# A change to a kernel

A Trainium2 kernel in Tile. Each change is traced through the code before it is run; then its result is given, and at the end why.

## The inputs

From the reference program:

~~~python
D_MODEL = 1024
BATCH = 1
SEQ = 256
DEPTH = 4
N_MIXERS = 3
HEAD_DIM = 64
RMS_EPS = 1e-6
NSA_HEADS = 16
NSA_GROUPS = 4
NSA_REP = NSA_HEADS // NSA_GROUPS
NSA_KV = NSA_GROUPS * HEAD_DIM
CMP_BLOCK = 32
CMP_STRIDE = 16
CMP_HIDDEN = 256
SLC_BLOCK = 64
SLC_TOPK = 16
WINDOW = 512
WIN_QBLOCK = 128
NSA_Q_CHUNK = 64
NSA_IN = NSA_HEADS * HEAD_DIM + 6 * NSA_KV + 3 * NSA_HEADS
NSA_SPLITS = [NSA_HEADS * HEAD_DIM + i * NSA_KV for i in range(7)]
MOBA_HEADS = 16
MOBA_BLOCK = 256
MOBA_TOPK = 3
MOBA_Q_CHUNK = 32
CONV_WIDTH = 3
D_FF = -(-8 * D_MODEL // (3 * 256)) * 256
kernel_name = "hybrid_nsa_moba_shortconv_trunk"
_drawn_inputs = setup_inputs
def setup_inputs(seed: int = 0) -> dict:
    key = jax.random.key(seed)
    ks = jax.random.split(key, 20)
    f32 = jnp.float32
    n_a = (DEPTH + 2) // 3
    n_b = (DEPTH + 1) // 3
    n_c = DEPTH // 3
    def w(k, shape, fan_in):
        return jax.random.normal(k, shape, f32) * (fan_in ** -0.5)
    def gain(k, shape):
        return 1.0 + 0.02 * jax.random.normal(k, shape, f32)
    return {
        "x": jax.random.normal(ks[0], (BATCH, SEQ, D_MODEL), f32),
        "norm_mix": gain(ks[1], (DEPTH, D_MODEL)),
        "norm_ffn": gain(ks[2], (DEPTH, D_MODEL)),
        "norm_final": gain(ks[3], (D_MODEL,)),
        "ffn_w_gate": w(ks[4], (DEPTH, D_MODEL, D_FF), D_MODEL),
        "ffn_w_up": w(ks[5], (DEPTH, D_MODEL, D_FF), D_MODEL),
        "ffn_w_down": w(ks[6], (DEPTH, D_FF, D_MODEL), D_FF),
        "nsa_w_in": w(ks[7], (n_a, D_MODEL, NSA_IN), D_MODEL),
        "nsa_w_out": w(ks[8], (n_a, NSA_HEADS * HEAD_DIM, D_MODEL), NSA_HEADS * HEAD_DIM),
        "nsa_cmp_pos_k": 0.1 * jax.random.normal(ks[9], (n_a, CMP_BLOCK, HEAD_DIM), f32),
        "nsa_cmp_pos_v": 0.1 * jax.random.normal(ks[10], (n_a, CMP_BLOCK, HEAD_DIM), f32),
        "nsa_cmp_k_w1": w(ks[11], (n_a, CMP_BLOCK * HEAD_DIM, CMP_HIDDEN), CMP_BLOCK * HEAD_DIM),
        "nsa_cmp_k_w2": w(ks[12], (n_a, CMP_HIDDEN, HEAD_DIM), CMP_HIDDEN),
        "nsa_cmp_v_w1": w(ks[13], (n_a, CMP_BLOCK * HEAD_DIM, CMP_HIDDEN), CMP_BLOCK * HEAD_DIM),
        "nsa_cmp_v_w2": w(ks[14], (n_a, CMP_HIDDEN, HEAD_DIM), CMP_HIDDEN),
        "moba_w_in": w(ks[15], (n_b, D_MODEL, 3 * MOBA_HEADS * HEAD_DIM), D_MODEL),
        "moba_w_out": w(ks[16], (n_b, MOBA_HEADS * HEAD_DIM, D_MODEL), MOBA_HEADS * HEAD_DIM),
        "conv_w_in": w(ks[17], (n_c, D_MODEL, 3 * D_MODEL), D_MODEL),
        "conv_w": w(ks[18], (n_c, CONV_WIDTH, D_MODEL), CONV_WIDTH),
        "conv_w_out": w(ks[19], (n_c, D_MODEL, D_MODEL), D_MODEL),
    }
def setup_inputs(seed=0):
    import zlib
    import numpy as np
    out = dict(_drawn_inputs(seed))
    spreads = {}
    factors = {'norm_final': 3.001, 'nsa_cmp_pos_k': 6.399}
    for name, (base, spread) in spreads.items():
        noise = np.random.default_rng([zlib.crc32(name.encode()), seed]).standard_normal(out[name].shape)
        drawn = base * np.exp(spread * noise) if base else spread * noise
        out[name] = __import__('jax').numpy.asarray(drawn.astype(out[name].dtype))
    for name, factor in factors.items():
        out[name] = (out[name] * factor).astype(out[name].dtype)
    return out
~~~

## The kernel

This version passes the check below.

~~~python
from contextlib import ExitStack
import numpy as np
import concourse.bass as bass
import concourse.tile as tile
from concourse import mybir
from concourse.masks import make_identity
F32 = mybir.dt.float32
F32R = mybir.dt.float32r
AF = mybir.ActivationFunctionType
OP = mybir.AluOpType
AX = mybir.AxisListType
PSUM = bass.MemoryType.PSUM
P = 128
D = 1024
S = 256
KT = D // P
NT = S // P
DFF = 2816
FT = DFF // P
DH = 64
EPS = 1e-6
QSCALE = 0.125
NEG = -3.0e38
PART = 8
LAYERS = range(4)
AHEAD = 5
RAW_BUFS = 4
W_BUFS = 5
PR_BUFS = 4
FF_BUFS = 24
ROW_BUFS = 7
PT_BUFS = 5
PS_BUFS = {"A": 4, "B": 3, "C": 1}
NSA_ORDER = ("A K0 q K3 F q F K1 F q F E G K2 q C c0 s D q s T t0 V q s T P q P s T P q T s "
             "c1 s P T t1 s P T s P T P T P").split()
MOBA_ORDER = ("V0 k k V1 q q k k s s q q T s k q s P T k T P q s P T q q P T k s T k s P s P T T P P").split()
LO = {"V": "vp", "q": "vp", "nsa_out": "p", "moba_out": "vvvp", "G": "vvp", "K": "vp", "A": "vp", "moba_q": "p", "moba_V": "vp", "moba_k": "vvvp"}
HI = {"q": "aav", "A": "aav", "G": "aav", "K": "av", "nsa_out": "a", "moba_out": "v", "moba_k": "avv", "moba_V": "aav", "moba_q": "avv", "V": "a"}
OUT_BANKS = "AAAB"
CMP_BANK = "B"
GELU = "vector"
CONE = "vector"
NPAIR = 8
NCMP = 15
TANH_C = 0.7978845608028654
class Kernel:
    def __init__(self, ctx, tc, ap):
        self.tc, self.nc, self.ap = tc, tc.nc, ap
        self.const = ctx.enter_context(tc.tile_pool(name="const", bufs=1))
        self.wp = ctx.enter_context(tc.tile_pool(name="wp", bufs=3))
        self.work = ctx.enter_context(tc.tile_pool(name="work", bufs=2))
        self.ps = ctx.enter_context(tc.tile_pool(name="ps", bufs=2, space=PSUM))
        self.pos = 0
        self.raw = {}
        self.parts = {}
        self.nblk = ap["w"].shape[0]
        self.names = [step for step, name, _, c in stream()
                      for _ in range(len(c) // P * (FT if name == "ffn_w_down" else 4 if step == "F" else KT))][::PART]
        self.n = 0
    def uid(self, s):
        self.n += 1
        return f"{s}_{self.n}"
    def sb(self, shape, tag, dt=F32, bufs=2):
        return self.work.tile(shape, dt, tag=tag, name=self.uid(tag), bufs=bufs)
    def ff(self, shape, dt=F32R):
        return self.work.tile(shape, dt, tag="ff", name=self.uid("ff"), bufs=FF_BUFS)
    def row(self):
        return self.sb([P, S], "row", bufs=ROW_BUFS)
    def bank(self, tag):
        return self.ps.tile([P, 512], F32, tag=tag, name=self.uid("ps" + tag), bufs=PS_BUFS[tag])
    def load_part(self, q, cut=1):
        t = self.wp.tile([P, PART * P], F32, tag="raw", name=f"raw{q}", bufs=RAW_BUFS)
        n = PART * P // cut
        for i in range(cut):
            self.nc.sync.dma_start(t[:, i * n:(i + 1) * n], self.ap["w"][q, :, i * n:(i + 1) * n])
        self.raw[q] = t
    def split_part(self, q):
        nc = self.nc
        if self.names[q] == "F":
            t = self.wp.tile([P, PART * P], F32, tag="whi", name=f"wf{q}", bufs=W_BUFS)
            nc.sync.dma_start(t, self.ap["w"][q])
            self.parts[q] = (t, t)
            return
        if q not in self.raw:
            self.load_part(q)
        src = self.raw.pop(q)
        hi = self.wp.tile([P, PART * P], F32R, tag="whi", name=f"whi{q}", bufs=W_BUFS)
        lo = self.wp.tile([P, PART * P], F32R, tag="wlo", name=f"wlo{q}", bufs=W_BUFS)
        lo_eng, hi_eng = (e.get(self.names[q], d) for e, d in ((LO, "v"), (HI, "a")))
        eng = {"p": nc.gpsimd, "v": nc.vector}[lo_eng[q % len(lo_eng)]]
        copy = {"a": nc.scalar.copy, "v": nc.vector.tensor_copy}[hi_eng[q % len(hi_eng)]]
        n = PART * P // (2 if q < 4 else 1)
        for o in range(0, PART * P, n):
            c = slice(o, o + n)
            copy(hi[:, c], src[:, c])
            eng.tensor_tensor(out=lo[:, c], in0=src[:, c], in1=hi[:, c].bitcast(F32), op=OP.subtract)
        self.parts[q] = (hi, lo)
    def take(self, n=1):
        q, o = divmod(self.pos, PART)
        assert o + n <= PART
        for x in range(q, min(q + AHEAD, self.nblk)):
            if x not in self.parts:
                self.split_part(x)
        self.pos += n
        hi, lo = self.parts[q]
        return hi[:, o * P:(o + n) * P], lo[:, o * P:(o + n) * P]
    def mm3(self, out, wt, act, first, last):
        mm = self.nc.tensor.matmul
        mm(out, wt[0], act[0], start=first, stop=False)
        mm(out, wt[0], act[1], start=False, stop=False)
        mm(out, wt[1], act[0], start=False, stop=last)
    def group(self, outs, acts):
        n = len(acts)
        for k, a in enumerate(acts):
            if k == n - 1 and self.sums is None:
                self.rms_sums()
            for o in outs:
                self.mm3(o, self.take(), (a[:, 0, :], a[:, 1, :]), k == 0, k == n - 1)
    def split(self, dst, src):
        self.nc.scalar.copy(dst[:, 0], src)
        self.nc.vector.tensor_tensor(out=dst[:, 1], in0=src, in1=dst[:, 0].bitcast(F32), op=OP.subtract)
    def prep(self, k, norm):
        nc = self.nc
        h = self.h[k]
        g = self.gain[:, norm, k:k + 1]
        if k == 0:
            self.at = [None] * KT
            self.scaled_rows = []
            self.ssq = None
        if norm < 8:
            a = self.work.tile([P, 2, S], F32R, tag="at", name=self.uid("at"), bufs=8)
            nc.vector.tensor_scalar(a[:, 0, :], h, g, None, op0=OP.mult)
            nc.vector.scalar_tensor_tensor(a[:, 1, :], h, g, a[:, 0, :].bitcast(F32), op0=OP.mult, op1=OP.subtract)
            self.at[k] = a
        else:
            hg = self.row()
            nc.vector.tensor_scalar(hg, h, g, None, op0=OP.mult)
            self.scaled_rows.append(hg)
        if k == 0:
            self.ssq = self.sb([P, S], "ssq", bufs=1)
            nc.scalar.activation(self.ssq, h, AF.Square)
            return
        sq = self.row()
        nc.scalar.activation(sq, h, AF.Square)
        if k < KT - 1:
            nc.gpsimd.tensor_tensor(out=self.ssq, in0=self.ssq, in1=sq, op=OP.add)
        else:
            self.sq = sq
    def turn_rows(self, k):
        if k == 0:
            self.turned = [[self.bank(c) for _ in range(NT)] for c in "AB"]
        for t in range(NT):
            c = slice(k % 4 * P, (k % 4 + 1) * P)
            self.nc.tensor.transpose(self.turned[k // 4][t][:, c], self.scaled_rows[k][:, t * P:(t + 1) * P],
                                     self.ident)
    def rms_sums(self):
        nc = self.nc
        pt = self.sums = self.bank("C" if self.norm == 8 else "B")
        for t in range(NT):
            c = slice(t * P, (t + 1) * P)
            nc.tensor.matmul(pt[:, t:t + 1], self.ssq[:, c], self.ones, start=True, stop=False)
            nc.tensor.matmul(pt[:, t:t + 1], self.sq[:, c], self.ones, start=False, stop=True)
    def rms_tokens(self):
        nc = self.nc
        v = self.sb([P, NT], "var")
        nc.vector.tensor_scalar(v, self.sums[:, :NT], 1.0 / D, EPS, op0=OP.mult, op1=OP.add)
        self.rstd = self.sb([P, NT], "rstd")
        nc.gpsimd.tensor_tensor(out=self.rstd, in0=v, in1=self.mhalf, op=OP.pow)
    def rms_rows(self):
        nc = self.nc
        pb = self.bank("B")
        for t in range(NT):
            nc.tensor.transpose(pb[:, t * P:(t + 1) * P], self.rstd[:, t:t + 1].to_broadcast([P, P]), self.ident)
        self.rb = self.sb([P, S], "rb", bufs=1)
        nc.vector.tensor_copy(self.rb, pb[:, :S])
    def begin(self, norm):
        self.norm, self.sums, self.rstd, self.rb = norm, None, None, None
        self.late = []
        return self.at
    def project(self, puts, at):
        ps = [self.bank("AABB"[i])[:, :S] for i in range(len(puts))]
        self.group(ps, at)
        self.late += zip(puts, ps)
        if self.rstd is None:
            self.rms_tokens()
            return
        if self.rb is None:
            self.rms_rows()
        for put, p in self.late:
            put(p)
        self.late = []
    def out_proj(self, acts, norm):
        m = 0
        for n in (4, 1, 1, 1, 1):
            ps = [self.bank(OUT_BANKS[i])[:, :S] for i in range(n)]
            self.group(ps, acts)
            for i, p in enumerate(ps):
                h = self.h[m + i]
                self.nc.vector.tensor_tensor(out=h, in0=p, in1=h, op=OP.add)
            for i in range(n):
                self.prep(m + i, norm)
            if norm == 8:
                for k in range(max(m - 4, 0), m + n - 4):
                    self.turn_rows(k)
            m += n
    def ffn(self, norm):
        nc = self.nc
        hs, at = [], self.begin(norm)
        def act(gu):
            sg, hf = self.row(), self.row()
            nc.scalar.activation(sg, gu[:, 0, :], AF.Silu)
            nc.vector.tensor_tensor(out=hf, in0=sg, in1=gu[:, 1, :], op=OP.mult)
            h2 = self.ff([P, 2, S])
            self.split(h2, hf)
            hs.append(h2)
        def products():
            p = self.bank("A").rearrange("p (a s) -> p a s", a=2)
            self.group([p[:, 0, :]], at)
            self.group([p[:, 1, :]], at)
            return p
        ps = [self.bank(c)[:, :S] for c in "AABB"]
        self.group(ps, at)
        self.rms_tokens()
        p = products()
        self.rms_rows()
        for f in range(2):
            gu = self.sb([P, 2, S], "gu")
            for i in range(2):
                nc.vector.tensor_tensor(out=gu[:, i, :], in0=ps[2 * f + i], in1=self.rb, op=OP.mult)
            act(gu)
        for f in range(2, FT):
            p = p if f == 2 else products()
            gu = self.sb([P, 2, S], "gu")
            nc.vector.tensor_tensor(out=gu, in0=p, in1=self.rb[:, None, :].to_broadcast([P, 2, S]), op=OP.mult)
            act(gu)
        self.out_proj(hs, norm + 1)
    def scaled(self, p):
        f = self.row()
        self.nc.vector.tensor_tensor(out=f, in0=p, in1=self.rb, op=OP.mult)
        return f
    def values(self, at, put):
        ws = [self.take(4) for _ in range(KT)]
        ps = [self.bank("A") for _ in range(NT)]
        mm = self.nc.tensor.matmul
        for k, a in enumerate(at):
            if k == KT - 1 and self.sums is None:
                self.rms_sums()
            for t, p in enumerate(ps):
                s = slice(t * P, (t + 1) * P)
                mm(p, a[:, 0, s], ws[k][0], start=(k == 0), stop=False)
                mm(p, a[:, 0, s], ws[k][1], start=False, stop=False)
                mm(p, a[:, 1, s], ws[k][0], start=False, stop=(k == KT - 1))
        if self.rstd is None:
            self.rms_tokens()
        for t, p in enumerate(ps):
            put(t, p)
    def softmax(self, cols, gates):
        nc = self.nc
        pr = self.sb([P, 3 * S], "pr", bufs=PR_BUFS)
        mn = self.sb([P, 4], "mn", bufs=3)
        den = self.sb([P, 4], "den", bufs=3)
        rc = self.sb([P, 4], "rc", bufs=3)
        for j, (src, c) in enumerate(cols):
            n = c.stop - c.start
            nc.vector.tensor_tensor_reduce(pr[:, c], src, self.mask[:, S - n:], -QSCALE, 3.0e38, OP.add, OP.min,
                                           mn[:, j:j + 1])
        for j, (src, c) in enumerate(cols):
            nc.scalar.activation(pr[:, c], pr[:, c], AF.Exp, bias=mn[:, j:j + 1],
                                 scale=-1.0, accum_out=den[:, j:j + 1])
        nc.vector.reciprocal(rc, den)
        for j, (src, c) in enumerate(cols):
            nc.gpsimd.tensor_scalar(pr[:, c], pr[:, c], rc[:, j:j + 1], gates[j], op0=OP.mult, op1=OP.mult)
        return pr
    def steps(self, order, does):
        n = {}
        for step in order:
            k = step[0]
            n[k] = int(step[1:]) if step[1:] else n.get(k, -1) + 1
            does[k](n[k])
    def put_keys(self, dst, p):
        nc = self.nc
        f = self.scaled(p)
        for i in range(2):
            r = slice(i * DH, (i + 1) * DH)
            nc.scalar.copy(dst[r, 0, i, :], f[r])
            nc.vector.tensor_tensor(out=dst[r, 1, i, :], in0=f[r], in1=dst[r, 0, i, :].bitcast(F32), op=OP.subtract)
    def pad_keys(self):
        for kt in self.keys:
            for a in range(2):
                self.nc.gpsimd.memset(kt[(1 - a) * DH:(2 - a) * DH, :, a, :].bitcast(F32), 0.0)
    def moba(self, norm):
        nc, at = self.nc, self.begin(norm)
        mm = nc.tensor.matmul
        v = [[], []]
        def put_values(t, p):
            r = self.rstd[:, t:t + 1]
            for c in range(2):
                x = self.ff([P, 2, S])
                src = p[:, c * S:(c + 1) * S]
                nc.scalar.activation(x[:, 0, :], src, AF.Identity, scale=r)
                nc.vector.scalar_tensor_tensor(x[:, 1, :], src, r, x[:, 0, :].bitcast(F32), op0=OP.mult,
                                               op1=OP.subtract)
                v[t].append(x)
        qs, outs, prs, pend = [], [], [], []
        def project_k(p):
            self.project([lambda x: self.put_keys(self.keys[p % 4], x)], at)
        def project_q(p):
            q = self.ff([P, 2, S])
            self.project([lambda x: self.split(q, self.scaled(x))], at)
            qs.append(q)
        def scores(p):
            q, kt = qs[p], self.keys[p % 4]
            s = []
            for t in range(NT):
                n = (t + 1) * P
                o = self.bank("A")[:, :2 * n].rearrange("p (a s) -> p a s", a=2)
                c = slice(t * P, (t + 1) * P)
                mm(o, q[:, 0, c], kt[:, 0, :, :n], start=True, stop=False)
                mm(o, q[:, 1, c], kt[:, 0, :, :n], start=False, stop=False)
                mm(o, q[:, 0, c], kt[:, 1, :, :n], start=False, stop=True)
                s.append(o)
            cols = [(s[t][:, i], slice((t + i) * S if t else i * P, (t + i + 1) * S if t else (i + 1) * P))
                    for t in range(NT) for i in range(2)]
            prs.append(self.softmax(cols, [1.0] * 4))
        def turn(p):
            pr = prs[p]
            b0, b1 = self.bank("B"), self.bank("B")
            for i in range(2):
                nc.tensor.transpose(b0[:, i * S:i * S + P], pr[:, i * P:(i + 1) * P], self.ident)
                o = (1 + i) * S
                nc.tensor.transpose(b0[:, i * S + P:(i + 1) * S], pr[:, o:o + P], self.ident)
                nc.tensor.transpose(b1[:, i * P:(i + 1) * P], pr[:, o + P:o + S], self.ident)
            t0 = self.sb([P, 2, 512], "pt", F32R, bufs=PT_BUFS)
            t1 = self.sb([P, 2, S], "pt", F32R, bufs=PT_BUFS)
            self.split(t0, b0)
            self.split(t1, b1[:, :S])
            pend.append((t0, t1))
        def weigh(p):
            t0, t1 = pend[p]
            o = self.bank("C")
            c = slice((p % 2) * P, (p % 2 + 1) * P)
            v0, v1 = ([v[t][p // 2][:, i, c] for i in range(2)] for t in range(2))
            self.mm3(o, v0, (t0[:, 0], t0[:, 1]), True, False)
            x = [t1[:, i].rearrange("p (a s) -> p a s", a=2) for i in range(2)]
            self.mm3(o.rearrange("p (a s) -> p a s", a=2)[:, :, P:], v1, x, False, True)
            d = self.ff([P, 2, S])
            for i in range(2):
                r = slice(i * DH, (i + 1) * DH)
                src = o[r, i * S:(i + 1) * S]
                nc.scalar.copy(d[r, 0, :], src)
                nc.vector.tensor_tensor(out=d[r, 1, :], in0=src, in1=d[r, 0, :].bitcast(F32), op=OP.subtract)
            outs.append(d)
        self.steps(MOBA_ORDER, {"V": lambda _: self.values(at, put_values), "k": project_k, "q": project_q,
                                "s": scores, "T": turn, "P": weigh})
        self.out_proj(outs, norm + 1)
    def nsa(self, j, norm):
        nc, at = self.nc, self.begin(norm)
        mm = nc.tensor.matmul
        w2 = self.sb([P, 2, 2, P], "w2", bufs=1)
        nc.sync.dma_start(w2, self.ap["w2"][j])
        pos = self.sb([P, 2, 16], "pos", bufs=1)
        nc.sync.dma_start(pos, self.ap["cpos"][j])
        xs = [self.sb([P, 656], "pt", bufs=PT_BUFS) for _ in range(2)]
        for a in range(2):
            nc.gpsimd.memset(xs[a][:, 512:], 0.0)
            x = xs[a][:, 512:640].rearrange("p (r c) -> p r c", c=16)
            for i in range(2):
                nc.vector.tensor_copy(x[:, :, i], pos[:, a, 8 * i:8 * i + 8])
        def put_raw(a, gp):
            def put(p):
                f = self.scaled(p)
                for i in range(2):
                    src = f[i * DH:(i + 1) * DH].rearrange("p (c r i) -> p i r c", i=2, r=8)
                    o = (2 * gp + i) * P
                    dst = xs[a][:, o:o + P].rearrange("p (r c) -> p r c", c=16)
                    nc.vector.tensor_copy(dst[:DH], src[:, 0])
                    nc.scalar.copy(dst[DH:], src[:, 1])
            return put
        def project_raw(_):
            self.project([put_raw(a, gp) for a in range(2) for gp in range(2)], at)
        def put_keys(b, gp):
            def put(p):
                f = self.scaled(p)
                for i in range(2):
                    kk = self.keys[2 * gp + i]
                    r, o = slice(i * DH, (i + 1) * DH), slice((1 - i) * DH, (2 - i) * DH)
                    nc.scalar.copy(kk[r, 0, b, :], f[r])
                    nc.scalar.copy(kk[o, 0, b, :], f[r])
                    for eng, d in ((nc.vector, r), (nc.gpsimd, o)):
                        eng.tensor_tensor(out=kk[d, 1, b, :], in0=f[r], in1=kk[r, 0, b, :].bitcast(F32),
                                          op=OP.subtract)
            return put
        gates = self.sb([P, NT, 48], "gates", bufs=1)
        def put_gates(p):
            f = self.scaled(p)
            pg = self.bank("B")
            for t in range(NT):
                nc.tensor.transpose(pg[:, t * P:(t + 1) * P], f[:, t * P:(t + 1) * P], self.ident)
            nc.scalar.activation(gates, pg[:, :S].rearrange("p (t c) -> p t c", t=NT)[:, :, 80:], AF.Exp, scale=-1.0)
            nc.vector.tensor_scalar(gates, gates, 1.0, None, op0=OP.add)
            nc.vector.reciprocal(gates, gates)
        qs = []
        def project_q(_):
            q = self.ff([P, 2, S])
            def put(p):
                f = self.scaled(p)
                for i in range(2):
                    r, o = slice(i * DH, (i + 1) * DH), slice((1 - i) * DH, (2 - i) * DH)
                    nc.scalar.copy(q[r, i, :], f[r])
                    nc.vector.tensor_tensor(out=q[o, i, :], in0=f[r], in1=q[r, i, :].bitcast(F32), op=OP.subtract)
            self.project([put], at)
            qs.append(q)
        hidden, vc, zk = [], [], self.zk
        pc = []
        def compress(n):
            if n == 0:
                pc.append(self.bank("B")[:, :320].rearrange("p (n c) -> p n c", n=4))
            for jj in range(4 * n, 4 * n + 4):
                w = self.take(4)[0]
                for i in range(4):
                    a, hf = divmod(i, 2)
                    x = xs[a]
                    src = bass.AP(tensor=x.tensor, offset=x.offset + jj % 8 * 16 + jj // 8,
                                  ap=[list(x.ap[0]), [P, 5], [1, 16]])
                    mm(pc[0][:, 2 * hf + a], w[:, i * P:(i + 1) * P], src, start=(jj == 0 and i == 0),
                       stop=(jj == 15), skip_group_check=True)
        def activate(_):
            eng = getattr(nc, GELU)
            p4 = pc[0]
            pb = self.sb([P, 4], "pb", bufs=1)
            nc.vector.tensor_copy(pb, p4[:, :, 64])
            x, ht = self.row(), self.row()
            x4 = x.rearrange("p (n c) -> p n c", n=4)
            nc.vector.tensor_tensor(out=x4, in0=p4[:, :, :64], in1=pb[:, :, None].to_broadcast([P, 4, DH]), op=OP.add)
            nc.scalar.activation(ht, x, AF.Square)
            eng.tensor_scalar(ht, ht, 0.044715, 1.0, op0=OP.mult, op1=OP.add)
            eng.tensor_tensor(out=ht, in0=ht, in1=x, op=OP.mult)
            nc.scalar.activation(ht, ht, AF.Tanh, scale=TANH_C)
            eng.tensor_scalar(ht, ht, 1.0, 0.5, op0=OP.add, op1=OP.mult)
            eng.tensor_tensor(out=x, in0=ht, in1=x, op=OP.mult)
            hidden.append(x.rearrange("p (i c) -> p i c", i=2))
        def compress_keys(_):
            gt = hidden[0]
            pk = self.bank("B")
            for i in range(2):
                mm(pk[:, :DH], w2[:, 0, i, :], gt[:, i, :DH], start=(i == 0), stop=(i == 1))
            src = pk[:, :DH].rearrange("p (g c) -> p g c", g=4)
            nc.scalar.copy(zk[:, :, 112:128], src)
            nc.vector.tensor_tensor(out=zk[:, :, 240:256], in0=src, in1=zk[:, :, 112:128].bitcast(F32), op=OP.subtract)
        def compress_values(_):
            gt = hidden[0]
            pv = self.bank("B")
            reps = []
            for g in range(4):
                rep = self.row().rearrange("p (i a c) -> p i a c", i=2, c=16)
                c = slice(DH + g * 16, DH + g * 16 + 16)
                nc.vector.tensor_copy(rep, gt[:, :, None, c].to_broadcast([P, 2, 8, 16]))
                reps.append(rep)
                x = self.ff([P, 4, P])
                nc.gpsimd.memset(x.bitcast(F32), 0.0)
                vc.append(x)
            for g in range(4):
                for i in range(2):
                    mm(pv[:, g * P:(g + 1) * P], reps[g][:, i].rearrange("p a c -> p (a c)"), w2[:, 1, i, :],
                       start=(i == 0), stop=(i == 1))
            for g in range(4):
                x, o = vc[g], g * P
                for r in range(4):
                    rows = slice(r * 32, (r + 1) * 32)
                    nc.scalar.copy(x[rows, r, :DH], pv[rows, o:o + DH])
                    nc.vector.tensor_tensor(out=x[rows, r, DH:], in0=pv[rows, o + DH:o + P],
                                            in1=x[rows, r, :DH].bitcast(F32), op=OP.subtract)
        ptc = self.sb([P, 4, S], "ptc", F32R, bufs=1)
        phs = []
        def compressed(gp):
            p = self.bank(CMP_BANK)
            for i in range(8):
                q = qs[4 * gp + i // 2][:, i % 2, :]
                for n, c in enumerate((112, 240)):
                    mm(p[:, :S], zk[:, 2 * gp + i // 4, c - 16 * i:c - 16 * i + P], q, start=(i == 0 and n == 0),
                       stop=(i == 7 and n == 1))
            sc = self.row()
            nc.scalar.copy(sc, p[:, :S])
            pq = self.bank(CMP_BANK)
            for t in range(NT):
                nc.tensor.transpose(pq[:, t * P:(t + 1) * P], sc[:, t * P:(t + 1) * P], self.ident)
            pc = self.row()
            p3 = pc.rearrange("p (h c) -> p h c", c=16)
            nc.vector.tensor_tensor(out=pc, in0=pq[:, :S], in1=self.cneg, op=OP.add)
            mx = self.sb([P, 16], "cmx")
            bc = mx[:, :, None].to_broadcast([P, 16, 16])
            nc.vector.tensor_reduce(out=mx, in_=p3, op=OP.max, axis=AX.X)
            nc.vector.tensor_tensor(out=p3, in0=p3, in1=bc, op=OP.subtract)
            nc.scalar.activation(pc, pc, AF.Exp, scale=QSCALE)
            getattr(nc, CONE).tensor_tensor(out=pc, in0=pc, in1=self.cone, op=OP.mult)
            nc.vector.tensor_reduce(out=mx, in_=p3, op=OP.add, axis=AX.X)
            nc.vector.tensor_scalar(mx, mx, 1e-30, None, op0=OP.max)
            nc.vector.reciprocal(mx, mx)
            m2 = mx.rearrange("p (t h) -> p t h", t=NT)
            nc.vector.tensor_tensor(out=m2, in0=m2, in1=gates[:, :, 8 * gp:8 * gp + 8], op=OP.mult)
            nc.vector.tensor_tensor(out=p3, in0=p3, in1=bc, op=OP.mult)
            ph = self.sb([P, 16, 2, 16], "ph", F32R, bufs=1)
            nc.scalar.copy(ph[:, :, 0, :], p3)
            nc.vector.tensor_tensor(out=ph[:, :, 1, :], in0=p3, in1=ph[:, :, 0, :].bitcast(F32), op=OP.subtract)
            phs.append(ph)
        def turn_compressed(gp):
            ph = phs[gp]
            pf = ph.bitcast(F32).rearrange("p (t g r) i c -> p t g (r i c)", t=NT, g=2)
            pt = self.bank(CMP_BANK)
            for g in range(2):
                for t in range(NT):
                    nc.tensor.transpose(pt[:, g * S + t * P:g * S + (t + 1) * P], pf[:, t, g, :], self.ident)
            nc.scalar.copy(ptc[:, 2 * gp:2 * gp + 2, :], pt.rearrange("p (g s) -> p g s", g=2))
        v = [[], []]
        def put_values(t, p):
            r = self.rstd[:, t:t + 1]
            for b in range(2):
                v[t].append([])
                for gp in range(2):
                    x = self.ff([P, 2, 3, DH])
                    o = b * S + gp * P
                    src = p[:, o:o + P].rearrange("p (g d) -> p g d", g=2)
                    nc.scalar.activation(x[:, :, 0::2, :], src[:, :, None, :].to_broadcast([P, 2, 2, DH]),
                                         AF.Identity, scale=r)
                    nc.vector.scalar_tensor_tensor(x[:, :, 1, :], src, r, x[:, :, 0, :].bitcast(F32), op0=OP.mult,
                                                   op1=OP.subtract)
                    v[t][b].append(x.rearrange("p g i d -> p g (i d)"))
        def scores(p):
            kk = self.keys[p // 2]
            s0 = self.bank("A").rearrange("p (i b s) -> p i b s", i=2, b=2)
            s1 = [self.bank("A").rearrange("p (b s) -> p b s", b=2) for _ in range(2)]
            for i in range(2):
                for n in range(2):
                    mm(s0[:, i], qs[p][:, i, :P], kk[:, n, :, :P], start=(n == 0), stop=(n == 1))
            for i in range(2):
                for n in range(2):
                    mm(s1[i], qs[p][:, i, P:], kk[:, n], start=(n == 0), stop=(n == 1))
            prs.append([])
            for i in range(2):
                cols = [(s0[:, i, b], slice(b * P, (b + 1) * P)) for b in range(2)]
                cols += [(s1[i][:, b], slice((1 + b) * S, (2 + b) * S)) for b in range(2)]
                h = 2 * p + i
                g = [gates[:, t, 16 * (b + 1) + h:16 * (b + 1) + h + 1] for t in range(2) for b in range(2)]
                prs[p].append(self.softmax(cols, g))
        prs, pend, outs = [], [], []
        def turn(p):
            b0, b1 = [self.bank("B") for _ in range(2)], self.bank("B")
            for i, pr in enumerate(prs[p]):
                for b in range(2):
                    c = (1 + b) * S
                    nc.tensor.transpose(b0[b][:, i * S:i * S + P], pr[:, b * P:(b + 1) * P], self.ident)
                    nc.tensor.transpose(b0[b][:, i * S + P:(i + 1) * S], pr[:, c:c + P], self.ident)
                    nc.tensor.transpose(b1[:, b * S + i * P:b * S + (i + 1) * P], pr[:, c + P:c + S], self.ident)
            t0 = []
            for b in range(2):
                x = self.sb([P, 2, 512], "pt", F32R, bufs=PT_BUFS)
                self.split(x, b0[b])
                t0.append(x)
            t1 = self.sb([P, 2, 512], "pt", F32R, bufs=PT_BUFS)
            self.split(t1, b1)
            pend.append((t0, t1))
        def weigh(p):
            g, (t0, t1) = p // 2, pend[p]
            o = self.bank("C")
            o3 = o.rearrange("p (i s) -> p i s", i=2)
            for b in range(2):
                for n in range(2):
                    c = slice(n * DH, n * DH + P)
                    mm(o, v[0][b][g // 2][:, g % 2, c], t0[b][:, n], start=(b == 0 and n == 0), stop=False)
            for b in range(2):
                for n in range(2):
                    c = slice(n * DH, n * DH + P)
                    x = t1[:, n, b * S:(b + 1) * S].rearrange("p (i s) -> p i s", i=2)
                    mm(o3[:, :, P:], v[1][b][g // 2][:, g % 2, c], x, start=False, stop=False)
            for i in range(2):
                mm(o3[:, i], vc[g][:, 2 * (p % 2) + i, :], ptc[:, g, :], start=False, stop=(i == 1))
            low = self.sb([P, 2, S], "gu")
            nc.scalar.copy(low[DH:], o3[DH:])
            f = self.row()
            for i in range(2):
                nc.vector.tensor_tensor(out=f[i * DH:(i + 1) * DH], in0=o3[:DH, i], in1=low[DH:, i], op=OP.add)
            d = self.ff([P, 2, S])
            self.split(d, f)
            outs.append(d)
        def project_keys(i):
            self.project([put_keys(i // 2, i % 2)], at)
        self.steps(NSA_ORDER, {
            "A": project_raw, "K": project_keys, "G": lambda _: self.project([put_gates], at),
            "F": compress, "E": activate, "C": compress_keys, "D": compress_values, "q": project_q,
            "c": compressed, "s": scores,
            "V": lambda _: self.values(at, put_values), "t": turn_compressed, "T": turn, "P": weigh})
        self.out_proj(outs, norm + 1)
    def conv(self, norm):
        nc, at = self.nc, self.begin(norm)
        outs = []
        def puts(c):
            cg, y = self.row(), self.row()
            zt = self.sb([P, 2 * S], "gu")
            nc.gpsimd.memset(zt[:, :2], 0.0)
            z = zt[:, 2:S + 2]
            def put_c(x):
                nc.vector.tensor_tensor(out=cg, in0=x, in1=self.rb, op=OP.mult)
                nc.gpsimd.tensor_tensor(out=cg, in0=cg, in1=self.rb, op=OP.mult)
            def put_u(x):
                nc.vector.tensor_tensor(out=z, in0=x, in1=cg, op=OP.mult)
                cw = self.cw
                nc.vector.tensor_scalar(y, z, cw[:, c, 2:3], None, op0=OP.mult)
                nc.vector.scalar_tensor_tensor(y, zt[:, 1:S + 1], cw[:, c, 1:2], y, op0=OP.mult, op1=OP.add)
                nc.vector.scalar_tensor_tensor(y, zt[:, 0:S], cw[:, c, 0:1], y, op0=OP.mult, op1=OP.add)
                nc.gpsimd.tensor_tensor(out=y, in0=y, in1=self.rb, op=OP.mult)
            def put_b(x):
                f = self.row()
                nc.vector.tensor_tensor(out=f, in0=x, in1=y, op=OP.mult)
                d = self.ff([P, 2, S])
                self.split(d, f)
                outs.append(d)
            return put_c, put_u, put_b
        for c in range(KT):
            if c == 0:
                self.project(puts(c), at)
            else:
                for put in puts(c):
                    self.project([put], at)
        self.out_proj(outs, norm + 1)
    def run(self):
        nc, const, ap = self.nc, self.const, self.ap
        self.gain = const.tile([P, 9, KT], F32, tag="gain", name="gain")
        nc.scalar.dma_start(self.gain, ap["gain"])
        self.h = []
        x = const.tile([P, KT, S], F32, tag="h", name="h")
        for k in range(KT):
            self.h.append(x[:, k, :])
        n = PART * P // 2
        for k in range(0, KT, 2):
            nc.sync.dma_start(x[:, k:k + 2, :], ap["xt"][:, k:k + 2, :])
            q = k // 4
            if k % 4 == 0:
                self.raw[q] = self.wp.tile([P, PART * P], F32, tag="raw", name=f"raw{q}", bufs=RAW_BUFS)
            c = slice(k % 4 // 2 * n, (k % 4 // 2 + 1) * n)
            nc.sync.dma_start(self.raw[q][:, c], ap["w"][q, :, c])
        for q in range(2, RAW_BUFS):
            self.load_part(q)
        def load(name, shape):
            t = const.tile(shape, F32, tag=name, name=name)
            nc.sync.dma_start(t, ap[name])
            return t
        self.mask = load("mask", [P, S])
        self.cneg = load("cneg", [P, S])
        self.cone = load("cone", [P, S])
        self.cw = load("cw", [P, KT, 3])
        self.ident = const.tile([P, P], F32, tag="ident", name="ident")
        make_identity(nc, self.ident)
        self.ones = const.tile([P, 1], F32, tag="ones", name="ones")
        nc.vector.memset(self.ones, 1.0)
        warm = const.tile([P, 1], F32, tag="warm", name="warm")
        nc.scalar.activation(warm, self.ones, AF.Exp)
        self.mhalf = const.tile([P, NT], F32, tag="mhalf", name="mhalf")
        nc.vector.memset(self.mhalf, -0.5)
        self.keys = [const.tile([P, 2, 2, S], F32R, tag=f"keys{i}", name=f"keys{i}") for i in range(4)]
        self.zk = const.tile([P, 4, 368], F32R, tag="zk", name="zk")
        nc.gpsimd.memset(self.zk.bitcast(F32), 0.0)
        for k in range(KT):
            self.prep(k, 0)
        for i in LAYERS:
            if i % 3 == 0:
                self.nsa(i // 3, 2 * i)
            elif i % 3 == 1:
                self.moba(2 * i)
            else:
                self.conv(2 * i)
            if i == 0:
                self.pad_keys()
            self.ffn(2 * i + 1)
        self.begin(8)
        for k in range(4, KT - 1):
            self.turn_rows(k)
        self.rms_sums()
        self.turn_rows(KT - 1)
        self.rms_tokens()
        for t in range(NT):
            for hf in range(2):
                o = self.ff([P, 512], F32)
                src, r = self.turned[hf][t], self.rstd[:, t:t + 1]
                if hf:
                    nc.scalar.activation(o, src, AF.Identity, scale=r)
                else:
                    nc.vector.tensor_scalar(o, src, r, None, op0=OP.mult)
                nc.sync.dma_start(ap["out"][t * P:(t + 1) * P, hf * 512:(hf + 1) * 512], o)
        assert self.pos == self.nblk * PART
def wide_tiles(w, cols):
    k, n = w.shape[0] // P, len(cols) // P
    return w[:, cols].reshape(k, P, n, P).transpose(0, 2, 1, 3).reshape(k * n, P, P)
def stream():
    r = lambda a, n: np.arange(a, a + n)
    out = lambda w, j, step: [(step, w, j, r(0, 512))] + [(step, w, j, r(m * P, P)) for m in range(4, KT)]
    s = []
    for i in LAYERS:
        j = i // 3
        n = {}
        if i % 3 == 0:
            for step in NSA_ORDER:
                k = step[0]
                n[k] = m = int(step[1:]) if step[1:] else n.get(k, -1) + 1
                cols = {"A": r(1024, 512), "K": r(1536 + m // 2 * 512 + m % 2 * P, P), "G": r(2480, P),
                        "V": np.concatenate([r(1792, 256), r(2304, 256)]), "q": r(m * P, P)}.get(k)
                if k == "F":
                    s.append((k, "nsa_cmp_w1", j, r(m * 512, 512)))
                elif cols is not None:
                    s.append((k, "nsa_w_in", j, cols))
            s += out("nsa_w_out", j, "nsa_out")
        elif i % 3 == 1:
            for step in MOBA_ORDER:
                k = step[0]
                n[k] = m = int(step[1:]) if step[1:] else n.get(k, -1) + 1
                cols = {"V": r(2048 + m * 512, 512), "k": r(1024 + m * P, P), "q": r(m * P, P)}.get(k)
                if cols is not None:
                    s.append(("moba_" + k, "moba_w_in", j, cols))
            s += out("moba_w_out", j, "moba_out")
        else:
            s.append(("conv", "conv_w_in", j, np.concatenate([r(b, P) for b in (1024, 2048, 0)])))
            for c in range(1, KT):
                s += [("conv", "conv_w_in", j, r(b + c * P, P)) for b in (1024, 2048, 0)]
            s += out("conv_w_out", j, "conv_out")
        s.append(("ffn", "ffn_gate_up", i, np.concatenate([r(c, P) for c in (0, DFF, P, DFF + P)])))
        for f in range(2, FT):
            s += [("ffn", "ffn_gate_up", i, r(b + f * P, P)) for b in (0, DFF)]
        s += out("ffn_w_down", i, "down")
    return s
def tiles(x):
    x = dict(x)
    x["ffn_gate_up"] = np.concatenate([x["ffn_w_gate"], x["ffn_w_up"]], axis=2)
    x["nsa_cmp_w1"] = np.concatenate([x["nsa_cmp_k_w1"], x["nsa_cmp_v_w1"]], axis=2)
    ts = []
    for step, name, j, c in stream():
        w = x[name][j]
        ts.append(wide_tiles(w[c], np.arange(512)) if step == "F" else wide_tiles(w, c))
    t = np.concatenate(ts)
    assert t.shape[0] % PART == 0
    return np.ascontiguousarray(t.reshape(-1, PART, P, P).transpose(0, 2, 1, 3)).reshape(-1, P, PART * P)
def layout(x):
    t = np.arange(S)
    own = np.where(np.arange(P)[:, None] >= np.arange(P)[None, :], 0.0, NEG)
    mask = np.concatenate([np.zeros((P, P)), own], axis=1).astype(np.float32)
    ends = np.arange(16) * 16 + 31
    ok = (ends[None, :] <= t[:, None]) & (np.arange(16) < NCMP)[None, :]
    ok = np.broadcast_to(ok.reshape(NT, P, 1, 16), (NT, P, 8, 16)).transpose(1, 0, 2, 3).reshape(P, S)
    gain = np.concatenate([np.stack([x["norm_mix"], x["norm_ffn"]], axis=1).reshape(8, D), x["norm_final"][None]])
    w2k = np.stack([x["nsa_cmp_k_w2"], x["nsa_cmp_k_w2"]], axis=2).reshape(2, 2, P, P)
    w2v = np.stack([x["nsa_cmp_v_w2"], x["nsa_cmp_v_w2"]], axis=2).reshape(2, 2, P, P)
    cpos = np.stack([x["nsa_cmp_pos_k"], x["nsa_cmp_pos_v"]], axis=1)
    return {
        "w": tiles(x),
        "xt": x["x"][0].T.reshape(KT, P, S).transpose(1, 0, 2),
        "gain": gain.reshape(9, KT, P).transpose(2, 0, 1),
        "mask": mask,
        "cneg": np.where(ok, 0.0, NEG).astype(np.float32),
        "cone": ok.astype(np.float32),
        "w2": np.stack([w2k, w2v], axis=1).transpose(0, 3, 1, 2, 4),
        "cpos": cpos.reshape(2, 2, 16, 2, DH).transpose(0, 3, 4, 1, 2).reshape(2, P, 2, 16),
        "cw": x["conv_w"][0].reshape(3, KT, P).transpose(2, 1, 0),
    }
def kernel(**inputs):
    import concourse.bacc as bacc
    from concourse.bass_utils import run_bass_kernel_spmd
    nc = bacc.Bacc("TRN2", target_bir_lowering=False, num_devices=1)
    arrays, ap = {}, {}
    for name, a in layout({k: np.asarray(v) for k, v in inputs.items()}).items():
        a = np.ascontiguousarray(a)
        arrays[f"in_{name}"] = a
        ap[name] = nc.dram_tensor(f"in_{name}", a.shape, mybir.dt.from_np(a.dtype), kind="ExternalInput").ap()
    ap["out"] = nc.dram_tensor("out", (S, D), F32, kind="ExternalOutput").ap()
    with tile.TileContext(nc) as tc, ExitStack() as ctx:
        Kernel(ctx, tc, ap).run()
    r = run_bass_kernel_spmd(nc, [arrays], core_ids=[0])
    return np.ascontiguousarray(r.results[0]["out"]).reshape(1, S, D)
~~~

## The check

Each version is built for the chip and then run in the instruction-level simulator with its race detector on. The run must end, and the outputs must be finite and agree with the reference within bounds. A version can fail by a data race, a semaphore race, a deadlock, NaN or inf, wrong values, a read of memory that it has not written, or a refusal by the build. The simulator fills memory that was never written with NaN and refuses most reads of bytes that still belong to an earlier tile. Tile gives a tile its slot at its first write; tiles of one tag take their slots in the order in which the code first writes them, while other ready work may be reordered; a deadlock over slots is found when the kernel is built.

## Change 1, to the kernel above

~~~diff
--- before.py
+++ after.py
@@ -109,6 +109,23 @@
         mm(out, wt[0], act[0], start=first, stop=False)
         mm(out, wt[0], act[1], start=False, stop=False)
         mm(out, wt[1], act[0], start=False, stop=last)
+    def group_wide(self, outs, acts):
+        mm = self.nc.tensor.matmul
+        m, n = len(outs), len(acts)
+        todo = [(k, o) for k in range(n) for o in range(m)]
+        while todo:
+            size = min(PART - self.pos % PART, len(todo))
+            run = [(k, o, self.take()) for k, o in todo[:size]]
+            todo = todo[size:]
+            if not todo and self.sums is None:
+                self.rms_sums()
+            def high(of):
+                for k, o, w in of:
+                    mm(outs[o], w[0], acts[k].rearrange("p i s -> p (i s)"), start=(k == 0), stop=(k == n - 1))
+            high(x for x in run if x[0] < n - 1)
+            for k, o, w in run:
+                mm(outs[o][:, :S], w[1], acts[k][:, 0, :], start=False, stop=False)
+            high(x for x in run if x[0] == n - 1)
     def group(self, outs, acts):
         n = len(acts)
         for k, a in enumerate(acts):
@@ -192,47 +209,63 @@
     def out_proj(self, acts, norm):
         m = 0
         for n in (4, 1, 1, 1, 1):
-            ps = [self.bank(OUT_BANKS[i])[:, :S] for i in range(n)]
-            self.group(ps, acts)
+            ps = [self.bank(OUT_BANKS[i]) for i in range(n)]
+            self.group_wide(ps, acts)
             for i, p in enumerate(ps):
                 h = self.h[m + i]
-                self.nc.vector.tensor_tensor(out=h, in0=p, in1=h, op=OP.add)
+                self.nc.vector.tensor_tensor(out=h, in0=p[:, :S], in1=h, op=OP.add)
+                self.nc.vector.tensor_tensor(out=h, in0=p[:, S:], in1=h, op=OP.add)
             for i in range(n):
                 self.prep(m + i, norm)
             if norm == 8:
                 for k in range(max(m - 4, 0), m + n - 4):
                     self.turn_rows(k)
             m += n
+    def normed(self, k, norm):
+        nc = self.nc
+        if k % 2 == 0:
+            self.pair = self.sb([P, 2, 2, S], "pt", F32R, bufs=PT_BUFS)
+        a, x = self.pair[:, k % 2], self.row()
+        nc.vector.scalar_tensor_tensor(x, self.h[k], self.gain[:, norm, k:k + 1], self.rb, op0=OP.mult, op1=OP.mult)
+        self.split(a, x)
+        return a
     def ffn(self, norm):
         nc = self.nc
-        hs, at = [], self.begin(norm)
-        def act(gu):
+        hs, at, final = [], self.begin(norm), []
+        def half(dst, p, scale):
+            nc.scalar.copy(dst, p[:, S:])
+            nc.vector.tensor_tensor(out=dst, in0=p[:, :S], in1=dst, op=OP.add)
+            if scale:
+                nc.vector.tensor_tensor(out=dst, in0=dst, in1=self.rb, op=OP.mult)
+        def act(pg, pu, scale):
+            gu = self.sb([P, 2, S], "gu")
             sg, hf = self.row(), self.row()
+            half(gu[:, 0, :], pg, scale)
             nc.scalar.activation(sg, gu[:, 0, :], AF.Silu)
+            half(gu[:, 1, :], pu, scale)
             nc.vector.tensor_tensor(out=hf, in0=sg, in1=gu[:, 1, :], op=OP.mult)
             h2 = self.ff([P, 2, S])
             self.split(h2, hf)
             hs.append(h2)
-        def products():
-            p = self.bank("A").rearrange("p (a s) -> p a s", a=2)
-            self.group([p[:, 0, :]], at)
-            self.group([p[:, 1, :]], at)
+        def products(f, a):
+            p = [self.bank(c) for c in ("AA", "CB", "AA", "AA", "BB")[f - 2 if f < 4 else 2 + f % 3]]
+            for o in p:
+                self.group_wide([o], a)
             return p
-        ps = [self.bank(c)[:, :S] for c in "AABB"]
-        self.group(ps, at)
+        ps = [self.bank(c) for c in "AABB"]
+        self.group_wide(ps, at)
         self.rms_tokens()
-        p = products()
+        p = products(2, at)
         self.rms_rows()
         for f in range(2):
-            gu = self.sb([P, 2, S], "gu")
-            for i in range(2):
-                nc.vector.tensor_tensor(out=gu[:, i, :], in0=ps[2 * f + i], in1=self.rb, op=OP.mult)
-            act(gu)
+            act(ps[2 * f], ps[2 * f + 1], True)
         for f in range(2, FT):
-            p = p if f == 2 else products()
-            gu = self.sb([P, 2, S], "gu")
-            nc.vector.tensor_tensor(out=gu, in0=p, in1=self.rb[:, None, :].to_broadcast([P, 2, S]), op=OP.mult)
-            act(gu)
+            late = f < 7
+            if f > 2:
+                p = products(f, at if late else final)
+            act(*p, late)
+            if len(final) < KT:
+                final += [self.normed(len(final) + i, norm) for i in range(2)]
         self.out_proj(hs, norm + 1)
     def scaled(self, p):
         f = self.row()
~~~

### Trace

1. Hunks in order.
- `group_wide` is new. It takes full [128,512] banks as `outs` and reads `acts[k]` as 512 columns. It takes weights in runs that stay inside one part.
- `out_proj` allocates whole banks (same `OUT_BANKS` tags), calls `group_wide`, and adds two bank halves into `h`.
- `normed` is new. It uses tag "pt" [P,2,2,S] F32R and one "row", and reads `h`, `gain` and `rb`.
- `ffn` has new `half`, `act` and `products` with banks from tags A, B and C. From f=7 on it reads `final` instead of `at`.

2. Arithmetic of `group_wide`. The `high` call multiplies `w[0]` by (hi|lo), so columns 0..255 hold Whi·ahi and columns 256..511 hold Whi·alo. The low call adds Wlo·ahi into `[:, :S]`. The sum of the two halves is the same three products as `mm3`. In `out_proj`, `in0=p[:, :S], in1=h` and then `in0=p[:, S:], in1=h` add both halves once.

3. Do the flags hold? For m=4, n=8 `todo` has 32 entries and `pos` is aligned, so there are four runs of 8, two k each.
- Run 0: high k=0 with start=True over all 512 columns of each of four banks, high k=1, then eight low products. No low product comes before its bank's start.
- Run 3 (k=6,7): high k=6, low k=6 and 7, then high k=7 with stop=True.
- Each output has its own bank, so one `first_mm` clear cannot hit another group, which is the case the Trainium skill's PSUM page warns of.

4. Unaligned case: `out_proj` after the ffn, n=22, m=1. The first call has 88 tiles, 11 parts. The next has 22 tiles in runs of 8,8,6, then 2,8,8,4, then 4,8,8,2, then 6,8,8.
- The run of 2 at the start is k=0,1: high 0 (start), high 1, low 0, low 1.
- The run of 2 at the end is k=20,21: high 20, low 20 and 21, high 21 (stop).
- n-1 is never 0, so start and stop never meet on one product. The four single calls add 88 tiles, so alignment returns.

5. Weight order. `todo` is k outer, o inner, which matches `transpose(0, 2, 1, 3)` in `wide_tiles` and the old `group`. The first ffn entry has columns (0, DFF, P, DFF+P), so `ps[0]`,`ps[1]` are gate and up of f=0, and `act(ps[2 * f], ps[2 * f + 1], True)` pairs them. `products` computes gate first, then up, as `for b in (0, DFF)` streams them.

6. Could taking eight tiles before any matmul jam the five whi slots? A run has `size = min(PART - self.pos % PART, ...)`, so all its takes are from one part q. Entering q traces the split of up to q+4, whose slot needs q-1 released. All matmuls on q-1 were traced earlier, and they wait on nothing traced later. The live set is q..q+4, exactly five.

7. Operand legality. The moving operand has 512 columns, within the limit, and the output is 512 fp32, one bank. `values` already forms 512-column F32R products. The acts are [P,2,S] F32R tiles: `at`, `h2`, the mixer `d`. `self.pair[:, k % 2]` keeps i and s contiguous, so "p (i s)" merges. Each VectorE instruction in `half` and `out_proj` has at most one PSUM input, any other being SBUF.

8. Who writes `final` before it is read? At f=2 `len(final)` is 0, and both comprehension items see that length before the extension: k=0,1. At f=3 it gives 2,3, at f=4 4,5, at f=5 6,7. f=6 adds none. `late = f < 7`, so the first reader is f=7, with all eight present. `self.pair` is renewed at k=0,2,4,6, and each half is filled by `split(a, x)`.

9. Value of `final`. `normed` gives h·g·rb. `h` changes only in `out_proj`, traced after the loop; `rb` is written by `rms_rows` before the first `act` and not again in this ffn. For f=7..21 `scale` is False, so rb is applied exactly once. For f=0..6 `half` applies it from `at`. Norm index: `self.at` was prepared with the same `norm` that `begin(norm)` gets, and `normed` uses `self.gain[:, norm, k:k + 1]`.

10. Slots of "pt". A pair is 2·2·256·4 = 4096 bytes, equal to [P,2,512] F32R, so the tag does not grow. Four pairs live together, with five slots. The mixer's pt tiles were last read by `weigh` or, for `xs`, by `compress`, traced before. The next mixer's pt tiles come after the f=21 products. "row" gains one short-lived tile per `normed`, read at once by `split`; "gu" is still one per `act`.

11. PSUM banks in ffn.
- Start: A,A,B,B plus sums in B makes B=3 of 3, A=2 of 4.
- `rms_tokens` reads sums. `products(2)` takes A,A, making 4. `rms_rows` takes the released B.
- f=3, index 1: "CB". C was last read by the mixer's `weigh`, or is unused in conv; B waits for the pb copy or the `act` of f=1, both traced earlier.
- f=4: index 3, "AA"; f=5: index 4, "BB"; f=6: index 2, "AA"; f=7: "AA"; f=8: "BB"; f=21: "AA".
- Every reader of a reused bank is traced before its new writer, because each pair's `act` precedes the next `products`. No circular wait appears.

12. Bank collisions. In `half`, ScalarE reads `p[:, S:]`, then VectorE reads `p[:, :S]` of the same bank. The VectorE add also reads `dst`, which the ScalarE copy wrote, so they are ordered; Tile also serialises two engines on one bank. Silu reads gu[:,0] only after both updates.

13. `rms_sums`. In ffn it runs in the last run, when `todo` is empty and `self.sums` is None, before the last matmuls. `ssq` and `sq` were completed by `prep(7)`. In `out_proj` `sums` is already set, since every block's first projection set it. For norm 8, `begin(8)` resets it and the direct call uses C, free since f=3.

14. Tail of norm 8. `turned` takes A,A,B,B after the first four outputs. Later single outputs use one A of the other two. All ffn banks were read by their `act` earlier. The `at` slots (8) are last read at f=6; for norms below 8 this is before the new `prep` writes them in `out_proj`.

15. Precision. `normed` rounds h·g·rb in fp32 and then splits it into hi and lo, the same grade as before. Halves summed in fp32 change only the order of addition.

16. Weighing. No fault was met. The riskiest new access is the read of `final` at f=7 from pairs sharing "pt"; it is closed by `late = f < 7` together with `if len(final) < KT`, which completes eight entries at f=5 in four of five slots. The low product into half of an open 512-column group comes next, and `start=(k == 0)` issued before it closes it. The forecast is that this version passes.

Verdict before the run: it passes the check (chance of passing: 91 in 100).

### Result

The version passed the check. It also gave the right result on a Trainium2 chip.

## Why change 1 passed

A near version read memory that it had not written, or went out of bounds:

~~~text
RuntimeError: Attempt to read data for psum tensor psA_289_2027 (id: 92) accessed memory that's potentially conflicting with
  - psA_244_1756 (line 70, 
~~~

From that version to this one:

~~~diff
--- before.py
+++ after.py
@@ -116,17 +116,15 @@
         while todo:
             size = min(PART - self.pos % PART, len(todo))
-            run, todo = todo[:size], todo[size:]
-            if run[-1][0] == n - 1 and self.sums is None:
+            run = [(k, o, self.take()) for k, o in todo[:size]]
+            todo = todo[size:]
+            if not todo and self.sums is None:
                 self.rms_sums()
-            ws = [self.take() for _ in run]
-            def high(stop):
-                for (k, o), w in zip(run, ws):
-                    mm(outs[o], w[0], acts[k].rearrange("p i s -> p (i s)"), start=(k == 0), stop=stop and k == n - 1)
-            if todo:
-                high(False)
-            for (k, o), w in zip(run, ws):
+            def high(of):
+                for k, o, w in of:
+                    mm(outs[o], w[0], acts[k].rearrange("p i s -> p (i s)"), start=(k == 0), stop=(k == n - 1))
+            high(x for x in run if x[0] < n - 1)
+            for k, o, w in run:
                 mm(outs[o][:, :S], w[1], acts[k][:, 0, :], start=False, stop=False)
-            if not todo:
-                high(True)
+            high(x for x in run if x[0] == n - 1)
     def group(self, outs, acts):
         n = len(acts)
~~~

The fragile point is a group that fits in one run: one output, eight tiles, `pos` aligned, as in `self.group_wide([o], a)` and in a mixer's single `out_proj` calls. `size` is 8 and `todo` is empty at once. In the passing version `high(x for x in run if x[0] < n - 1)` issues k=0 to 6 first. The k=0 product has `start=(k == 0)` and covers all 512 columns, so every low product, with `start=False`, adds onto this tile's own data.

The near version issued its first `high` only under `if todo:`. In a one-run group it skipped that call, so the low products with `start=False` came first, into a bank no product of this tile had started. By the skill's PSUM page, such a product adds to old contents where the bit is set. The message fits: an access to `psA_289_2027` met bytes of the earlier `psA_244_1756`. The tile is likely that of a one-run group; the message does not name its call. The later k=0 high product, with `start`, would also have overwritten the sum of all the low products already issued in that group. Four-output groups hid this, because their first run leaves `todo` non-empty. The rule comes from the code and the PSUM page. The passing version also gave the right result on the chip.

The trace in hindsight. The forecast was right. Steps 3 and 4 decided it: high k=0 before any low product. They ran four-output and 22-tile groups by hand but never the aligned single output with eight tiles in one run, where the near version broke; step 16 covers it only in general words.

Step 14 is false: "`turned` takes A,A,B,B after the first four outputs". With m=0 the range is empty; m=4 gives `range(0, 1)`, so the banks are taken after the fifth output's group. The counts in steps 4, 8 and 11 recount correctly. The result settles the doubts over the shared "pt" and PSUM slots in this build.

To carry over. When matmuls of an accumulation group are reordered by runs, trace the shortest group, where the first run is also the last, and check that the product with start covering the whole used region is issued before any without it.
